# A change to a kernel

A Trainium2 kernel in Tile for eight cores. Each change is traced through the code before it is run; then its result is given, and at the end why.

## The inputs

From the reference program:

~~~python
D_MODEL = 1024
BATCH = 1
SEQ = 1024
DEPTH = 2
HEAD_DIM = 64
ROPE_THETA = 10000.0
EPS = 1e-6
N_MIXERS = 2
DIL_GROUPS = ((128, 1), (512, 4), (2048, 16))
N_DIL_GROUPS = len(DIL_GROUPS)
DIL_HEADS = D_MODEL // HEAD_DIM
DIL_WIDTH = DIL_HEADS * HEAD_DIM
DIL_IN = 3 * N_DIL_GROUPS * DIL_WIDTH + DIL_WIDTH
DIFF_HEADS = D_MODEL // HEAD_DIM // 2
DIFF_QK_DIM = HEAD_DIM
DIFF_V_DIM = 2 * HEAD_DIM
DIFF_WIDTH = DIFF_HEADS * DIFF_V_DIM
DIFF_QK_WIDTH = 2 * DIFF_HEADS * DIFF_QK_DIM
DIFF_IN = 2 * DIFF_QK_WIDTH + 2 * DIFF_WIDTH
Q_BLOCK = 128
N_DIL_LAYERS = (DEPTH + 1) // 2
N_DIFF_LAYERS = DEPTH // 2
kernel_name = "hybrid_dilated_diff_attention_trunk"
_drawn_inputs = setup_float32
def setup_float32(seed: int = 0) -> dict:
    key = jax.random.key(0)
    ks = jax.random.split(key, 12)
    f32 = jnp.float32
    x = jax.random.normal(ks[0], (BATCH, SEQ, D_MODEL), f32)
    norm_pre = 1.0 + 0.05 * jax.random.normal(ks[1], (DEPTH, D_MODEL), f32)
    norm_post = 1.0 + 0.05 * jax.random.normal(ks[2], (DEPTH, D_MODEL), f32)
    dil_w_in = jax.random.normal(ks[3], (N_DIL_LAYERS, D_MODEL, DIL_IN), f32) * D_MODEL ** -0.5
    dil_w_out = jax.random.normal(ks[4], (N_DIL_LAYERS, DIL_WIDTH, D_MODEL), f32) * DIL_WIDTH ** -0.5
    diff_w_in = jax.random.normal(ks[5], (N_DIFF_LAYERS, D_MODEL, DIFF_IN), f32) * D_MODEL ** -0.5
    diff_w_out = jax.random.normal(ks[6], (N_DIFF_LAYERS, DIFF_WIDTH, D_MODEL), f32) * DIFF_WIDTH ** -0.5
    diff_lambda_q1 = 0.1 * jax.random.normal(ks[7], (N_DIFF_LAYERS, DIFF_QK_DIM), f32)
    diff_lambda_k1 = 0.1 * jax.random.normal(ks[8], (N_DIFF_LAYERS, DIFF_QK_DIM), f32)
    diff_lambda_q2 = 0.1 * jax.random.normal(ks[9], (N_DIFF_LAYERS, DIFF_QK_DIM), f32)
    diff_lambda_k2 = 0.1 * jax.random.normal(ks[10], (N_DIFF_LAYERS, DIFF_QK_DIM), f32)
    diff_subln = 1.0 + 0.05 * jax.random.normal(ks[11], (N_DIFF_LAYERS, DIFF_V_DIM), f32)
    return {"x": x, "norm_pre": norm_pre, "norm_post": norm_post,
            "dil_w_in": dil_w_in, "dil_w_out": dil_w_out,
            "diff_w_in": diff_w_in, "diff_w_out": diff_w_out,
            "diff_lambda_q1": diff_lambda_q1, "diff_lambda_k1": diff_lambda_k1,
            "diff_lambda_q2": diff_lambda_q2, "diff_lambda_k2": diff_lambda_k2,
            "diff_subln": diff_subln}
def setup_float32(seed=0):
    import zlib
    import numpy as np
    out = dict(_drawn_inputs(seed))
    spreads = {}
    factors = {'diff_lambda_q2': 23.962,
     'diff_lambda_k2': 46.168,
     'diff_lambda_q1': 8.0,
     'diff_lambda_k1': 8.0}
    for name, (base, spread) in spreads.items():
        noise = np.random.default_rng([zlib.crc32(name.encode()), seed]).standard_normal(out[name].shape)
        drawn = base * np.exp(spread * noise) if base else spread * noise
        out[name] = __import__('jax').numpy.asarray(drawn.astype(out[name].dtype))
    for name, factor in factors.items():
        out[name] = (out[name] * factor).astype(out[name].dtype)
    return out
def setup_inputs():
    return {k: jnp.asarray(v).astype(jnp.bfloat16) for k, v in setup_float32(0).items()}
~~~

## The kernel

This version passes the check below.

~~~python
import heapq
import math
import numpy as np
import ml_dtypes
import concourse.bass as bass
from concourse import mybir
BF = mybir.dt.bfloat16
F32 = mybir.dt.float32
AF = mybir.ActivationFunctionType
ALU = mybir.AluOpType
EPS = 1e-6
GROUPS = [list(range(8))]
LAMBDA_INIT = 0.8 - 0.6 * math.exp(-0.3)
SCALE = 0.125
SQ_MAX = 1.845e19
MS_MAX = 3.4028235e38 / 256.0
def input_shard_spec():
    return {}
def _tables():
    f = 10000.0 ** (-np.arange(0, 64, 2, dtype=np.float32) / 64.0)
    pos = np.arange(1024, dtype=np.float32)
    ang = (f[:, None] * pos[None, :]).astype(np.float32)
    p = np.arange(128)
    cos = np.cos(ang)[p % 32]
    sin = np.sin(ang)[p % 32] * np.where((p % 64) < 32, -1.0, 1.0)[:, None]
    rope = np.stack([cos, sin], 1)
    own = np.zeros((8, 128, 2, 128), np.float32)
    for c in range(8):
        tok = np.concatenate([256 * q + 32 * c + np.arange(32) for q in range(4)])
        own[c] = rope[:, :, tok]
    k = p[:, None]
    q = p[None, :]
    m = np.zeros((128, 4, 128), np.float32)
    m[:, 0] = k <= q
    m[:, 1] = k >= q
    m[:, 2] = (k % 4 == q % 4) & (k // 4 <= q // 4)
    m[:, 3] = k % 4 == q % 4
    ident = np.eye(128, dtype=np.float32)
    swap = np.zeros((128, 128), np.float32)
    swap[p, p ^ 32] = 1.0
    fold = ((k % 32) == (q % 32)).astype(np.float32)
    sel = np.zeros((4, 128), np.float32)
    sel[p // 32, p] = 1.0
    hl = np.zeros((8, 4, 128), np.float32)
    for b in range(4):
        hl[b, b] = hl[4 + b, b] = 1.0
    return rope, own, m, ident, swap, fold, sel, hl
class Net:
    def __init__(self, tc, ins, out):
        self.tc, self.nc, self.ins, self.out = tc, tc.nc, ins, out
        self.now, self.queue, self.seq, self.busy, self.done = 0.0, [], 0, False, set()
    def defer(self, delay, fn, *args):
        self.seq += 1
        heapq.heappush(self.queue, (self.now + delay, self.seq, fn, args))
    def pop(self):
        due, _, fn, args = heapq.heappop(self.queue)
        self.now = max(self.now, due)
        self.busy = True
        fn(*args)
        self.busy = False
    def tick(self, us):
        self.now += us
        if not self.busy:
            while self.queue and self.queue[0][0] <= self.now:
                self.pop()
    def need(self, key):
        assert not self.busy
        while key not in self.done:
            self.pop()
    def flush(self):
        while self.queue:
            self.pop()
    def rstd(self, src_ap, n, tag):
        nc, sm = self.nc, self.small
        v = sm.tile([128, n], F32, tag="rs_v" + tag, bufs=2, name="rs_v")
        self.rstd_ins = nc.vector.tensor_scalar_add(v[:], src_ap, EPS)
        r = sm.tile([128, n], F32, tag="rs_r" + tag, bufs=2, name="rs_r")
        nc.gpsimd.tensor_tensor(r[:], v[:], self.mhalf[:, 0:n], op=ALU.pow)
        return r
    def pt_tile(self, shape, name):
        return self.big.tile(shape, BF, tag="pT", bufs=12, name=name)
    def slot(self, name):
        return self.big.tile([128, 1024], BF, tag="U", bufs=42, name=name)
    def pj(self):
        return self.ps.tile([128, 512], F32, tag="pj", bufs=6, name="pj")
    def pjb(self, shape):
        return self.ps.tile(shape, BF, tag="pj", bufs=6, name="pjb")
    def prologue(self):
        nc, tc, ins = self.nc, self.tc, self.ins
        rope, own, m, ident, swap, fold, sel, hl = _tables()
        b16 = ml_dtypes.bfloat16
        con, big = self.con, self.big
        t = lambda a, n: nc.inline_tensor(np.ascontiguousarray(a), name=n)
        d_rope = t(rope.reshape(128, 2048).astype(b16), "c_rope")
        d_own = t(own.reshape(1024, 256).astype(b16), "c_own")
        d_mask = t(m.reshape(128, 512).astype(b16), "c_mask")
        d_idsw = t(np.concatenate([ident, swap], 1).astype(b16), "c_idsw")
        d_fold = t(fold.astype(np.float32), "c_fold")
        d_sel = t(sel.astype(b16), "c_sel")
        d_hl = t(hl.reshape(8, 512).astype(b16), "c_hl")
        self.x = [None] * 8
        xv = ins["x"][0].rearrange("(t p) d -> p t d", p=128)
        def load_x(tt):
            self.x[tt] = self.slot("x%d" % tt)
            nc.sync.dma_start(self.x[tt][:], xv[:, tt, :])
        load_x(0)
        self.idsw = con.tile([128, 256], BF, name="idsw")
        self.ident, self.swap = self.idsw[:, 0:128], self.idsw[:, 128:256]
        nc.sync.dma_start(self.idsw[:], d_idsw[:])
        load_x(1)
        rows = con.tile([8, 128], BF, name="rows")
        self.hl = con.tile([8, 4, 128], BF, name="hl")
        nc.sync.dma_start(rows[0:8, :], ins["norm_pre"][0].rearrange("(k p) -> k p", p=128))
        pid = nc.sync.partition_id()
        self.w0 = {}
        wv = ins["dil_w_in"][0].rearrange("(k p) c -> p k c", p=128)
        colbase = {"gate": 9216}
        for g in range(3):
            colbase["q%d" % g] = 1024 * g
            colbase["k%d" % g] = 3072 + 1024 * g
            colbase["v%d" % g] = 6144 + 1024 * g
        def load_w0(name):
            w = self.slot("w0" + name)[:].rearrange("p (k c) -> p k c", k=8)
            self.w0[name] = w
            nc.sync.dma_start(w, wv[:, :, bass.ds(pid * 128 + colbase[name], 128)])
        load_x(2)
        load_x(3)
        load_w0("v0")
        nc.sync.dma_start(self.hl[:], d_hl[:].rearrange("k (b e) -> k b e", b=4))
        load_w0("k0")
        self.rope = con.tile([128, 2, 1024], BF, name="rope")
        nc.sync.dma_start(self.rope[:, :, 0:512], d_rope[:].rearrange("p (a t) -> p a t", a=2)[:, :, 0:512])
        load_w0("q0")
        self.mask = con.tile([128, 4, 128], BF, name="mask")
        nc.sync.dma_start(self.mask[:], d_mask[:].rearrange("p (a t) -> p a t", a=4))
        for n in ("v1", "k1", "q1", "v2"):
            load_w0(n)
        load_x(4)
        load_x(5)
        load_w0("k2")
        load_x(6)
        load_w0("q2")
        load_x(7)
        load_w0("gate")
        nc.sync.dma_start(self.rope[:, :, 512:1024], d_rope[:].rearrange("p (a t) -> p a t", a=2)[:, :, 512:1024])
        row1 = con.tile([1, 128], BF, name="row1")
        nc.sync.dma_start(row1[:], ins["diff_subln"][0:1, :])
        self.row1 = row1
        self.own = con.tile([128, 2, 128], BF, name="own")
        nc.sync.dma_start(self.own[:], d_own[bass.ds(pid * 128, 128), :].rearrange("p (a t) -> p a t", a=2))
        self.xr = con.tile([128, 4, 256], BF, name="xr")
        xo = ins["x"][0].rearrange("(q c t) (j e) -> c j t q e", q=4, c=8, t=32, j=4)
        for j in range(4):
            nc.sync.dma_start(self.xr[32 * j:32 * j + 32], xo[bass.ds(pid, 1), j, :, :, :].rearrange("o t q e -> (o t) q e"))
        brow = con.tile([4, 3, 256], BF, name="brow")
        for i, v in enumerate((ins["norm_post"][0], ins["norm_pre"][1], ins["norm_post"][1])):
            nc.sync.dma_start(brow[:, i, :], v.rearrange("(j e) -> j e", j=4))
        sel_t = con.tile([4, 128], BF, name="sel")
        nc.sync.dma_start(sel_t[:], d_sel[:])
        self.fold = con.tile([128, 128], F32, name="fold")
        nc.sync.dma_start(self.fold[:], d_fold[:])
        lrow = con.tile([1, 4, 64], BF, name="lrow")
        for i, n in enumerate(("diff_lambda_q1", "diff_lambda_k1", "diff_lambda_q2", "diff_lambda_k2")):
            nc.sync.dma_start(lrow[:, i, :], ins[n][0:1, :])
        wov = ins["dil_w_out"][0].rearrange("(k p) c -> p k c", p=128)
        self.wo0 = []
        for r in range(8):
            self.wo0.append(self.slot("wo0_%d" % r))
            nc.sync.dma_start(self.wo0[r][:], wov[:, r, :])
        self.ones = con.tile([1, 128], BF, name="ones")
        nc.vector.memset(self.ones[:], 1.0)
        self.mhalf = con.tile([128, 4], F32, name="mhalf")
        nc.gpsimd.memset(self.mhalf[:], -0.5)
        self.one = con.tile([1, 1], F32, name="one")
        nc.vector.memset(self.one[:], 1.0)
        self.ones64 = con.tile([128, 64], BF, name="ones64")
        nc.vector.memset(self.ones64[:], 1.0)
        pt = self.pjb([128, 8])
        nc.tensor.transpose(pt[:], rows[:], self.ident[0:8, 0:8])
        g0 = con.tile([128, 8], BF, name="g0")
        nc.vector.tensor_copy(g0[:], pt[:])
        self.g0 = self.pt_tile([128, 8, 128], "g0x")
        nc.gpsimd.tensor_copy(self.g0[:], g0[:].unsqueeze(2).to_broadcast([128, 8, 128]))
        self.brow, self.sel_t, self.lrow = brow, sel_t, lrow
    def load_l1(self, part):
        nc, ins, big = self.nc, self.ins, self.big
        w1v = ins["diff_w_in"][0].rearrange("(k p) c -> p k c", p=128)
        wo1v = ins["diff_w_out"][0].rearrange("(k p) c -> p k c", p=128)
        for n in part:
            src, base = (wo1v, 0) if n == "o" else (w1v, {"k": 1024, "q": 0, "v": 2048, "g": 3072}[n])
            self.w1[n] = []
            if n in "go":
                half = big.tile([128, 4, 1024], BF, tag="T", bufs=2, name="w1t" + n)
                nc.sync.dma_start(half[:, 0:2, :], src[:, 0:2, base:base + 1024])
                nc.sync.dma_start(half[:, 2:4, :], src[:, 2:4, base:base + 1024])
                self.w1[n] = [half[:, k, :] for k in range(4)]
            for k in range(len(self.w1[n]), 8):
                w = self.slot("w1%s%d" % (n, k))
                nc.sync.dma_start(w[:], src[:, k, base:base + 1024])
                self.w1[n].append(w[:])
    def late_consts(self):
        nc, con = self.nc, self.con
        self.gb = con.tile([128, 3, 256], BF, name="gb")
        for i, w in ((0, 2), (2, 1)):
            p = self.pj()
            nc.tensor.matmul(p[:, 0:256 * w], self.sel_t[:], self.brow[:, i:i + w, :].rearrange("p a e -> p (a e)"), start=True, stop=True)
            nc.scalar.copy(self.gb[:, i:i + w, :].rearrange("p a e -> p (a e)"), p[:, 0:256 * w])
        p = self.pj()
        nc.tensor.matmul(p[:, 0:256], self.ones[:], self.lrow[:].rearrange("p a e -> p (a e)"), start=True, stop=True)
        lv = self.work.tile([128, 4, 64], F32, tag="f2", bufs=2, name="lv")
        nc.vector.tensor_copy(lv[:].rearrange("p a e -> p (a e)"), p[:, 0:256])
        ls = con.tile([128, 2], F32, name="ls")
        lj = self.work.tile([128, 64], F32, tag="ot", bufs=3, name="lj")
        for i in range(2):
            nc.vector.scalar_tensor_tensor(lj[:], lv[:, 2 * i, :], 1.0, lv[:, 2 * i + 1, :], op0=ALU.mult, op1=ALU.mult, accum_out=ls[:, i:i + 1])
        pt = self.pjb([128, 1])
        nc.tensor.transpose(pt[:], self.row1[:], self.ident[0:1, 0:1])
        self.sub = con.tile([128, 1], F32, name="sub")
        nc.vector.tensor_scalar_mul(self.sub[:], pt[:], 0.5 * 0.5 ** 0.5 * (1.0 - LAMBDA_INIT))
        le = con.tile([128, 2], F32, name="le")
        nc.scalar.activation(le[:], ls[:], AF.Exp)
        self.nlam = con.tile([128, 1], F32, name="nlam")
        nc.vector.scalar_tensor_tensor(self.nlam[:], le[:, 1:2], -LAMBDA_INIT, le[:, 0:1], op0=ALU.add, op1=ALU.subtract)
    def norm_x(self, tt):
        nc = self.nc
        h, b = tt // 4, tt % 4
        x = self.x[tt][:]
        junk = self.work.tile([128, 1024], BF, tag="junkx", bufs=1, name="junk")
        ms = self.msx[h][:, b:b + 1]
        nc.scalar.activation(junk[:], x, AF.Square, scale=1.0 / 32.0, accum_out=ms)
    def norm_r(self, h):
        nc, sm = self.nc, self.small
        r = self.rt[h]
        v = sm.tile([128, 4], F32, tag="rxv", bufs=2, name="rxv")
        nc.vector.tensor_scalar_add(v[:], self.msx[h][:], EPS)
        nc.gpsimd.tensor_tensor(r[:, 0:4], v[:], self.mhalf[:, 0:4], op=ALU.pow)
        hl = sm.tile([128, 8], BF, tag="rhl", bufs=2, name="rhl")
        nc.vector.tensor_copy(hl[:, 0:4], r[:, 0:4])
        nc.vector.tensor_tensor(hl[:, 4:8], r[:, 0:4], hl[:, 0:4], op=ALU.subtract)
        def bcast():
            pt = self.pjb([8, 128])
            nc.tensor.transpose(pt[:], hl[:], self.ident)
            rT = sm.tile([8, 128], BF, tag="rT", bufs=2, name="rT")
            nc.vector.tensor_copy(rT[:], pt[:])
            self.tick(0.1)
            self.defer(0.8, spread, rT)
        def spread(rT):
            p = self.pj()
            for b in range(4):
                nc.tensor.matmul(p[:, 128 * b:128 * b + 128], self.hl[:, b, :], rT[:], start=True, stop=True)
            t = self.rope[:, :, 512 * h:512 * h + 512]
            with self.tc.high_priority():
                nc.vector.tensor_tensor(t, t, p[:].unsqueeze(1).to_broadcast([128, 2, 512]), op=ALU.mult)
            self.done.add("spread%d" % h)
            rb = self.rb[h] = self.work.tile([128, 512], F32, tag="rb", bufs=1, name="rb")
            nc.scalar.copy(rb[:], p[:])
            self.tick(0.3)
            self.defer(1.4, perm, rb)
        def perm(rb):
            pp = self.pj()
            for b in range(4):
                nc.tensor.matmul(pp[:, b:b + 1], rb[0:1, :].rearrange("p (i r) -> p r i", r=4)[:, b, :], self.one[:], start=True, stop=True)
            nc.vector.tensor_copy(r[:, 4:8], pp[:, 0:4])
            self.done.add("perm%d" % h)
            self.tick(0.2)
        self.defer(1.9 if h == 0 else 3.0, bcast)
    def fold_g0(self, name, eng):
        w = self.w0[name]
        eng.tensor_tensor(w, w, self.g0[:], op=ALU.mult)
    def norm_xt(self, tt):
        nc = self.nc
        h, b = tt // 4, tt % 4
        pt = self.pjb([128, 8, 128])
        for k in range(8):
            nc.tensor.transpose(pt[:, k, :], self.x[tt][:, 128 * k:128 * k + 128], self.ident)
        dst = self.uT[h][:, :, 128 * b:128 * b + 128]
        if tt in (0, 2, 3, 5, 7):
            nc.vector.tensor_copy(dst, pt[:])
        else:
            nc.scalar.copy(dst, pt[:])
        self.tick(0.53)
    def cols(self, g, ap, b):
        if g == 0:
            return ap[:, 128 * b:128 * b + 128]
        return ap.rearrange("p (i r) -> p r i", r=4)[:, b, :]
    def proj_v(self, h, g, pre=None):
        nc = self.nc
        p = self.pj()
        for b in range(4):
            if pre is not None:
                pre(b)
            for k in range(8):
                nc.tensor.matmul(p[:, 128 * b:128 * b + 128], self.cols(g, self.uT[h][:, k, :], b), self.w0["v%d" % g][:, k, :], start=(k == 0), stop=(k == 7))
            if b < 3:
                self.tick(0.48)
        assert g == 0 or "perm%d" % h in self.done
        r = self.rt[h][:, 0:4] if g == 0 else self.rt[h][:, 4:8]
        nc.vector.tensor_tensor(self.v0[h][g][:], p[:].rearrange("p (b e) -> p b e", b=4), r.unsqueeze(2).to_broadcast([128, 4, 128]), op=ALU.mult)
        self.tick(0.48)
    def rope_apply(self, dst, psum, cos, sin, view, after=None):
        nc = self.nc
        sb = self.work.tile([128, 512], BF, tag="rp_sb", bufs=2, name="rp_sb")
        nc.scalar.copy(sb[:], psum[:])
        t1 = self.work.tile([128, 512], BF, tag="rp_t1", bufs=2, name="rp_t1")
        nc.vector.tensor_tensor(view(t1[:]), view(sb[:]), cos, op=ALU.mult)
        def fin():
            pr = self.pj()
            nc.tensor.matmul(pr[:], self.swap, sb[:], start=True, stop=True)
            t2 = self.work.tile([128, 512], BF, tag="rp_t2", bufs=2, name="rp_t2")
            nc.vector.tensor_tensor(view(t2[:]), view(pr[:]), sin, op=ALU.mult)
            nc.vector.tensor_tensor(dst, t1[:], t2[:], op=ALU.add)
            self.tick(0.22)
            if after is not None:
                after()
        self.defer(1.0, fin)
    def proj_qk(self, h, n, g, after=None):
        nc = self.nc
        p = self.pj()
        for k in range(8):
            nc.tensor.matmul(p[:], self.w0["%s%d" % (n, g)][:, k, :], self.uT[h][:, k, :], start=(k == 0), stop=(k == 7))
            if k % 2 == 1 and k < 7:
                self.tick(0.43)
        assert "spread%d" % h in self.done
        s = slice(512 * h, 512 * h + 512)
        dst = (self.q0 if n == "q" else self.k0)[h][g]
        self.rope_apply(dst, p, self.rope[:, 0, s], self.rope[:, 1, s], lambda a: a, after)
        self.tick(0.43)
    def proj_gate(self, h):
        nc = self.nc
        p = self.pj()
        for k in range(8):
            nc.tensor.matmul(p[:], self.w0["gate"][:, k, :], self.uT[h][:, k, :], start=(k == 0), stop=(k == 7))
            if k % 2 == 1 and k < 7:
                self.tick(0.43)
        t = self.work.tile([128, 512], F32, tag="f2", bufs=2, name="gt0")
        nc.vector.tensor_tensor(t[:], p[:], self.rb[h][:], op=ALU.mult)
        self.sg0[h] = self.silu2(t[:], [128, 512], "sg0")
        self.tick(0.43)
    def silu2(self, p, shape, tag):
        nc = self.nc
        th = self.work.tile([128, 512], BF, tag="th", bufs=2, name="th")
        nc.scalar.activation(th[:], p, AF.Tanh, scale=0.5)
        sg = self.work.tile(shape, BF, tag=tag, bufs=2, name="sg")
        nc.vector.scalar_tensor_tensor(sg[:], th[:], 1.0, p, op0=ALU.add, op1=ALU.mult)
        return sg
    def att0_unit(self, h, g, kind, after=None):
        nc = self.nc
        prev = kind == "prev"
        bs = [b for b in range(4) if not (prev and g == 0 and h == 0 and b == 0)]
        lo = 128 * bs[0]
        sc = [self.pj(), self.pj()]
        def key(b):
            if not prev:
                return h, b
            if g == 0:
                return (h, b - 1) if b else (h - 1, 3)
            return h - 1, b
        for b in bs:
            kh, kb = key(b)
            for hh in range(2):
                r = slice(64 * hh, 64 * hh + 64)
                nc.tensor.matmul(sc[hh][:, 128 * b:128 * b + 128], self.cols(g, self.k0[kh][g][r, :], kb), self.cols(g, self.q0[h][g][r, :], b), start=True, stop=True)
        pT = self.pt_tile([128, 2, 512], "pT")
        for hh in range(2):
            nc.scalar.activation(pT[:, hh, lo:], sc[hh][:, lo:], AF.Exp, scale=SCALE)
        mi = (2 if g == 2 else 0) + (1 if prev else 0)
        for hh in range(2):
            v = pT[:, hh, lo:].rearrange("p (b e) -> p b e", e=128)
            nc.vector.tensor_tensor(v, v, self.mask[:, mi:mi + 1, :].to_broadcast([128, len(bs), 128]), op=ALU.mult)
        first = g == 0 and not prev
        last = g == 2 and (prev or h == 0)
        self.tick(0.55)
        def pv():
            if first:
                self.ov[h] = [self.ps.tile([128, 512], F32, tag="ov", bufs=2, name="ov%d" % i) for i in range(2)]
            num, den = self.ov[h]
            for b in bs:
                kh, kb = key(b)
                for o, lhs in ((num, lambda hh: self.v0[kh][g][:, kb, 64 * hh:64 * hh + 64]), (den, lambda hh: self.ones64[:])):
                    for hh in range(2):
                        nc.tensor.matmul(self.cols(g, o[64 * hh:64 * hh + 64, :], b), lhs(hh), pT[:, hh, 128 * b:128 * b + 128], start=first and b == 0, stop=last and b == 3, tile_position=(0, 64 * hh))
            self.tick(0.55)
            if last:
                self.l0_fin(h)
        self.defer(2.4, pv)
    def l0_att(self, h, g):
        def run():
            self.att0_unit(h, g, "own")
            if g == 0 or h == 1:
                self.defer(1.0, self.att0_unit, h, g, "prev")
        self.defer(1.6, run)
    def l0_fin(self, h):
        with self.tc.high_priority():
            self.l0_fin_(h)
        self.defer(4.7 if h else 14.0, self.mid, h)
    def l0_fin_(self, h):
        nc, tc = self.nc, self.tc
        yt = self.work.tile([128, 512], BF, tag="yt", bufs=1, name="yt")
        den = self.work.tile([128, 512], F32, tag="f2", bufs=2, name="den")
        rc = self.small.tile([128, 16], F32, tag="rc", bufs=2, name="rc")
        rec = self.work.tile([128, 512], F32, tag="f2", bufs=2, name="rec")
        blk = lambda a: a.rearrange("p (c j) -> p c j", j=32)
        num, dn = self.ov[h]
        nc.vector.transpose(den[:], dn[:])
        nc.vector.reciprocal(rc[:], blk(den[:])[:, :, 0])
        nc.vector.transpose(blk(rec[:]), rc[:].unsqueeze(2).to_broadcast([128, 16, 32]))
        nc.vector.scalar_tensor_tensor(yt[:], num[:], 0.5, rec[:], op0=ALU.mult, op1=ALU.mult)
        ys = self.work.tile([128, 8, 64], BF, tag="ys", bufs=1, name="ys")
        tv = lambda a: a.rearrange("w (p s t) -> w p s t", p=2, s=8)
        nc.vector.tensor_tensor(ys[:].rearrange("w s (p t) -> w p s t", p=2), tv(yt[:]), tv(self.sg0[h][:]), op=ALU.mult)
        ya = self.ya[h]
        with tc.collective(replica_groups=GROUPS, shared_outs=[ya[:]], sems=1) as cc:
            inc = cc.remote_dma_broadcast_einops(ya[:], ys[:], remote_sem=cc.sems[0], rearrange="R P S F -> S P R F")
            cc.wait_inc(cc.sems[0], inc, acquire=[ya[:]])
    def mean_sq(self, aps, tag, delay, then, side=None):
        nc, tc = self.nc, self.tc
        n = len(aps)
        ss = self.small.tile([128, n], F32, tag="ss" + tag, bufs=2, name="ss")
        with tc.high_priority():
            for i, a in enumerate(aps):
                junk = self.work.tile([128, 256], BF, tag="junk", bufs=2, name="junkq")
                nc.scalar.activation(junk[:], a, AF.Square, scale=1.0 / 32.0, accum_out=ss[:, i:i + 1])
        def fin():
            with tc.high_priority():
                pf = self.pj()
                nc.tensor.matmul(pf[:, 0:n], self.fold[:], ss[:], start=True, stop=True)
                r = self.rstd(pf[:, 0:n], n, tag)
                if side is not None:
                    with tc.issue_after(self.rstd_ins.ins):
                        side()
                self.tick(0.15)
                then(r)
        self.defer(delay, fin)
    def outproj(self, lhs, wo, po, width):
        nc = self.nc
        for r in range(8):
            for j in range(4):
                nc.tensor.matmul(po[32 * j:32 * j + 32, :], lhs(r), wo[r][:, 256 * j:256 * j + 256], start=(r == 0), stop=(r == 7), tile_position=(0, 32 * j))
    def mid(self, h):
        nc, tc = self.nc, self.tc
        po = self.pj()
        for q in range(2):
            self.outproj(lambda r: self.ya[h][:, r, 32 * q:32 * q + 32], self.wo0, po[:, 256 * q:256 * q + 256], 256)
            self.tick(1.1)
        h1 = self.h1[h]
        g3 = lambda i: self.gb[:, i:i + 1, :].to_broadcast([128, 2, 256])
        u = self.work.tile([128, 2, 256], BF, tag="u1", bufs=1, name="u1")
        pt = {}
        def post(r):
            for q in range(2):
                nc.vector.scalar_tensor_tensor(h1[:, q, :], pg[:, q, :], r[:, q:q + 1], self.xr[:, 2 * h + q, :], op0=ALU.mult, op1=ALU.add)
            hg = self.work.tile([128, 2, 256], F32, tag="f2", bufs=2, name="hg")
            self.mean_sq([h1[:, 0, :], h1[:, 1, :]], "m", 2.6, lambda r: pre(r, hg),
                         side=lambda: nc.vector.tensor_tensor(hg[:], h1[:], g3(1), op=ALU.mult))
            self.done.add("fold2_%d" % h)
        def pre(r, hg):
            nc.vector.tensor_scalar_mul(u[:, 0, :], hg[:, 0, :], r[:, 0:1])
            nc.scalar.mul(u[:, 1, :], hg[:, 1, :], r[:, 1:2])
            self.done.add("fold3_%d" % h)
            self.defer(1.6, trans)
        def trans():
            pt = self.pjb([128, 4, 128])
            for q in range(2):
                for c in range(2):
                    nc.tensor.transpose(pt[:, 2 * q + c, :], u[:, q, 128 * c:128 * c + 128], self.ident)
            with tc.high_priority():
                nc.vector.tensor_copy(self.u1T[h][:], pt[:].rearrange("p (q c) (j t) -> p q c j t", q=2, j=4))
            self.tick(0.3)
            self.done.add("u1T%d" % h)
        pg = self.work.tile([128, 2, 256], F32, tag="f2", bufs=2, name="pg")
        self.mean_sq([po[:, 0:256], po[:, 256:512]], "m", 1.2, post,
                     side=lambda: nc.vector.tensor_tensor(pg[:], po[:].rearrange("p (q e) -> p q e", q=2), g3(0), op=ALU.mult))
    def l1_chunk(self, h, n):
        nc = self.nc
        p = self.pj()
        for m in range(8):
            for k in range(8):
                nc.tensor.matmul(p[:, 64 * m:64 * m + 64], self.w1[n][k][:, 128 * m:128 * m + 128], self.u1T[h][:, :, k % 2, k // 2, :], start=(k == 0), stop=(k == 7))
            if m < 7:
                self.tick(0.27)
        return p
    def l1_proj(self, h, order):
        nc = self.nc
        v3 = lambda a: a.rearrange("p (m t) -> p m t", m=8)
        own = lambda i: self.own[:, i:i + 1, 64 * h:64 * h + 64].to_broadcast([128, 8, 64])
        for n in order:
            p = self.l1_chunk(h, n)
            if n == "g":
                continue
            src = self.work.tile([128, 8, 64], BF, tag="src" + n, bufs=1, name="src" + n)
            flat = src[:].rearrange("p m t -> p (m t)")
            if n == "v":
                nc.scalar.copy(flat, p[:])
                self.l1_send(h, n, src)
            else:
                self.rope_apply(flat, p, own(0), own(1), v3, after=lambda n=n, src=src: self.l1_send(h, n, src))
            self.tick(0.27)
    def l1_send(self, h, n, src):
        tc = self.tc
        dst = {"k": self.kT, "q": self.qT, "v": self.vT}[n][h]
        with tc.collective(replica_groups=GROUPS, shared_outs=[dst[:]], sems=1) as cc:
            inc = cc.remote_dma_broadcast_einops(dst[:], src[:], remote_sem=cc.sems[0], rearrange="R P S (q t) -> S P q R t", sizes={"q": 2})
            cc.wait_inc(cc.sems[0], inc, acquire=[dst[:]])
        self.defer(4.0 if n == "v" else 4.6, self.done.add, n + "T%d" % h)
    def l1_gate(self, h):
        p = self.l1_chunk(h, "g")
        self.sg1[h] = self.silu2(p[:], [128, 512], "sg1")
        self.tick(0.27)
    def tile1(self, ap, b):
        return ap.rearrange("d q r t -> d (q r t)")[:, 128 * b:128 * b + 128]
    def l1_vt(self, h):
        nc = self.nc
        pt = self.pjb([128, 4, 128])
        for b in range(4):
            nc.tensor.transpose(pt[:, b, :], self.tile1(self.vT[h], b), self.ident)
        nc.vector.tensor_copy(self.v1[:, 4 * h:4 * h + 4, 0:128], pt[:])
        self.tick(0.3)
    def l1_scores(self, h, kt):
        nc = self.nc
        b0 = max(0, kt - 4 * h)
        kh, kb = kt // 4, kt % 4
        sc = [self.pj(), self.pj()]
        qv = self.qT[h][:].rearrange("d q r t -> d (q r t)")
        lo = 128 * b0
        for s in range(2):
            r = slice(64 * s, 64 * s + 64)
            nc.tensor.matmul(sc[s][:, lo:], self.tile1(self.kT[kh][r], kb), qv[r, lo:], start=True, stop=True)
        pT = self.pt_tile([128, 2, 512], "p1T")
        lo = 128 * b0
        for s in range(2):
            nc.scalar.activation(pT[:, s, lo:], sc[s][:, lo:], AF.Exp, scale=SCALE)
        if kt >= 4 * h:
            v = pT[:, :, lo:lo + 128]
            nc.vector.tensor_tensor(v, v, self.mask[:, 0:1, :].to_broadcast([128, 2, 128]), op=ALU.mult)
        self.p1[h][kt] = pT
        self.tick(0.3)
    def l1_pv(self, h, b, pTs, pc):
        nc = self.nc
        o = self.ps.tile([128, 2, 256], F32, tag="ov", bufs=2, name="oq")
        n = 4 * h + b + 1
        for s in range(2):
            for kt in range(n):
                nc.tensor.matmul(o[:, s, 0:129], pTs[kt][:, s, 128 * b:128 * b + 128], self.v1[:, kt, 0:129], start=(kt == 0), stop=(kt == n - 1))
        self.tick(0.14 * n)
        sm, wk = self.small, self.work
        with self.tc.high_priority(None if h else 0):
            r = sm.tile([128, 2], F32, tag="r1", bufs=3, name="r1")
            nc.vector.reciprocal(r[:], o[:, :, 128:129].rearrange("p s e -> p (s e)"))
            rl = sm.tile([128, 1], F32, tag="rl", bufs=3, name="rl")
            nc.vector.tensor_tensor(rl[:], r[:, 1:2], self.nlam[:], op=ALU.mult)
            t = wk.tile([128, 128], F32, tag="ot", bufs=3, name="ot")
            nc.scalar.mul(t[:], o[:, 0, 0:128], r[:, 0:1])
            od = wk.tile([128, 128], F32, tag="od", bufs=3, name="od")
            nc.vector.scalar_tensor_tensor(od[:], o[:, 1, 0:128], rl[:], t[:], op0=ALU.mult, op1=ALU.add)
            nc.vector.tensor_scalar(od[:], od[:], SQ_MAX, -SQ_MAX, op0=ALU.min, op1=ALU.max)
            ms = sm.tile([128, 1], F32, tag="oms", bufs=3, name="oms")
            junk = wk.tile([128, 128], BF, tag="junk", bufs=2, name="junko")
            nc.scalar.activation(junk[:], od[:], AF.Square, scale=1.0 / 16.0, accum_out=ms[:])
        self.defer(1.6, self.l1_nrm, h, pc, od, ms)
    def l1_nrm(self, h, pc, od, ms):
        nc, sm, wk = self.nc, self.small, self.work
        with self.tc.high_priority(None if h else 0):
            r0 = sm.tile([128, 1], F32, tag="or0", bufs=3, name="or0")
            v = sm.tile([128, 1], F32, tag="orv", bufs=3, name="orv")
            nc.vector.tensor_scalar_add(v[:], ms[:], 0.5 * EPS)
            nc.gpsimd.tensor_tensor(r0[:], v[:], self.mhalf[:, 0:1], op=ALU.pow)
            lt = sm.tile([128, 1], F32, tag="olt", bufs=3, name="olt")
            nc.vector.tensor_scalar(lt[:], ms[:], MS_MAX, None, op0=ALU.is_lt)
            ob = wk.tile([128, 128], BF, tag="ob", bufs=3, name="ob")
            nc.vector.tensor_scalar(ob[:], od[:], r0[:], lt[:], op0=ALU.mult, op1=ALU.mult)
        self.obs[pc].append(ob)
        if len(self.obs[pc]) == 2:
            self.defer(1.1, self.exchange, h, pc)
    def piece(self, h, b):
        self.l1_pv(h, b, self.p1[h], 2 * h + b // 2)
    def exchange(self, h, pc):
        nc, tc = self.nc, self.tc
        with tc.high_priority(None if h else 0):
            pt = self.pjb([128, 2, 128])
            for i in range(2):
                nc.tensor.transpose(pt[:, i, :], self.obs[pc][i][:], self.ident)
            ysrc = self.work.tile([128, 8, 32], BF, tag="ys1", bufs=2, name="ys1")
            nc.vector.tensor_scalar_mul(ysrc[:].rearrange("p s t -> p (s t)"), pt[:].rearrange("p a e -> p (a e)"), self.sub[:])
            y3 = self.y3[pc]
            with tc.collective(replica_groups=GROUPS, shared_outs=[y3[:]], sems=1) as cc:
                inc = cc.remote_dma_broadcast_einops(y3[:], ysrc[:], remote_sem=cc.sems[0], rearrange="R P S F -> S P R F")
                cc.wait_inc(cc.sems[0], inc, acquire=[y3[:]])
        self.tick(0.15)
        if h == 1:
            self.defer(2.4, self.piece_out, h, pc % 2)
        else:
            self.done.add("y3%d" % pc)
    def piece_out(self, h, q):
        nc, tc = self.nc, self.tc
        pc = 2 * h + q
        yg = self.work.tile([128, 8, 32], BF, tag="yg", bufs=2, name="yg")
        nc.vector.tensor_tensor(yg[:], self.y3[pc][:], self.sg1[h][:].rearrange("p (m t) -> p m t", m=8)[:, :, 32 * q:32 * q + 32], op=ALU.mult)
        po = self.pj()
        self.outproj(lambda r: yg[:, r, :], self.w1["o"], po[:, 0:256], 256)
        self.tick(0.9)
        f = self.work.tile([128, 256], F32, tag="fin", bufs=1, name="fin")
        def fin(r):
            fo = self.work.tile([128, 256], BF, tag="fo", bufs=2, name="fo")
            nc.vector.scalar_tensor_tensor(fo[:], f[:], r[:], self.h1[h][:, q, :], op0=ALU.mult, op1=ALU.add)
            gt = self.big.tile([128, 8, 256], BF, tag="gt", bufs=2, name="gt")[:]
            with tc.collective(replica_groups=GROUPS, shared_outs=[gt], sems=1) as cc:
                inc = cc.remote_dma_broadcast_einops(gt, fo[:], remote_sem=cc.sems[0], repeat="R P F -> S P R F")
                cc.wait_inc(cc.sems[0], inc, acquire=[gt])
            ov = self.out[0].rearrange("(q r t) (j e) -> q j t r e", q=4, r=8, j=4)
            for j in range(4):
                nc.sync.dma_start(ov[pc, j], gt[32 * j:32 * j + 32])
        self.mean_sq([po[:, 0:256]], "p", 0.8, fin, side=lambda: nc.vector.tensor_tensor(f[:], po[:, 0:256], self.gb[:, 2, :], op=ALU.mult))
    def run(self):
        tc, nc = self.tc, self.nc
        with tc.sbuf_pool(name="con", bufs=1) as con, tc.sbuf_pool(name="big", bufs=1) as big, \
                tc.sbuf_pool(name="work", bufs=2) as work, tc.sbuf_pool(name="small", bufs=4) as small, \
                tc.psum_pool(name="ps", bufs=1) as ps:
            self.con, self.big, self.work, self.small, self.ps = con, big, work, small, ps
            self.prologue()
            H = range(2)
            self.uT = [big.tile([128, 8, 512], BF, tag="T", bufs=2, name="uT%d" % h) for h in H]
            self.w1, self.rb = {}, [None, None]
            self.msx = [con.tile([128, 4], F32, name="msx%d" % h) for h in H]
            self.rt = [con.tile([128, 8], F32, name="rt%d" % h) for h in H]
            self.qk0 = [[self.pt_tile([128, 2, 512], "qk%d_%d" % (h, g)) for g in range(3)] for h in H]
            self.k0 = [[t[:, 0, :] for t in r] for r in self.qk0]
            self.q0 = [[t[:, 1, :] for t in r] for r in self.qk0]
            self.v0 = [[con.tile([128, 4, 128], BF, name="v%d_%d" % (h, g)) for g in range(3)] for h in H]
            self.ya = [big.tile([128, 8, 64], BF, name="ya%d" % h) for h in H]
            self.h1 = [big.tile([128, 2, 256], F32, name="h1%d" % h) for h in H]
            self.u1T = [big.tile([128, 2, 2, 4, 32], BF, name="u1T%d" % h) for h in H]
            self.kT = [big.tile([128, 2, 8, 32], BF, name="kT%d" % h) for h in H]
            self.qT = [big.tile([128, 2, 8, 32], BF, name="qT%d" % h) for h in H]
            self.vT = [big.tile([128, 2, 8, 32], BF, name="vT%d" % h) for h in H]
            self.v1 = big.tile([128, 8, 130], BF, name="v1")
            self.y3 = [big.tile([128, 8, 32], BF, name="y3%d" % i) for i in range(4)]
            self.obs = [[] for _ in range(4)]
            self.sg1, self.sg0, self.ov, self.p1 = [None, None], [None, None], [None, None], [{}, {}]
            nc.vector.memset(self.v1[:, :, 128:130], 1.0)
            with tc.manual_schedule(engines={mybir.EngineType.PE, mybir.EngineType.Pool}):
                self.program()
    def program(self):
        nc = self.nc
        for tt in range(4):
            self.norm_x(tt)
            self.norm_xt(tt)
            if tt == 1:
                self.fold_g0("v0", nc.vector)
        self.fold_g0("k0", nc.vector)
        self.fold_g0("q0", nc.vector)
        self.norm_r(0)
        for n in ("v1", "k1", "q1", "v2", "k2", "q2", "gate"):
            self.fold_g0(n, nc.gpsimd if n in ("q1", "k2", "gate") else nc.vector)
        for h in range(2):
            for g in range(3):
                self.proj_v(h, g)
                self.proj_qk(h, "k", g)
                self.proj_qk(h, "q", g, after=lambda h=h, g=g: self.l0_att(h, g))
                if h == 0 and g > 0:
                    for tt in (2 * g + 2, 2 * g + 3):
                        self.norm_x(tt)
                        self.defer(3.0 + (tt % 2), self.norm_xt, tt)
                    if g == 2:
                        self.norm_r(1)
            self.proj_gate(h)
            if h == 0:
                self.late_consts()
                self.load_l1("kqvgo")
        self.need("u1T0")
        self.l1_proj(0, "vkq")
        self.need("fold2_1")
        self.l1_gate(0)
        self.need("fold3_1")
        self.l1_scores(0, 0)
        self.l1_vt(0)
        self.l1_scores(0, 1)
        self.need("u1T1")
        self.l1_proj(1, "q")
        self.l1_scores(0, 2)
        self.l1_proj(1, "k")
        self.l1_scores(0, 3)
        for b in range(4):
            self.piece(0, b)
        self.l1_proj(1, "v")
        for kt in range(8):
            self.defer(0.9 * kt if kt < 5 else 1.8 + 0.55 * kt, self.l1_scores, 1, kt)
        self.defer(3.0, self.l1_vt, 1)
        for b, t in enumerate((5.6, 6.2, 7.0, 7.6)):
            self.defer(t, self.piece, 1, b)
        self.defer(0.5, self.piece_out, 0, 0)
        self.defer(1.6, self.piece_out, 0, 1)
        self.l1_gate(1)
        self.flush()
def kernel(tc, ins, outs):
    Net(tc, ins, outs[0]).run()
~~~

## The check

Each version is built for the chip and then run in the instruction-level simulator with its race detector on. The run must end, and the outputs must be finite and agree with the reference within bounds. A version can fail by a data race, a semaphore race, a deadlock, NaN or inf, wrong values, a read of memory that it has not written, or a refusal by the build. The simulator fills memory that was never written with NaN and refuses most reads of bytes that still belong to an earlier tile. Tile gives a tile its slot at its first write; tiles of one tag take their slots in the order in which the code first writes them, while other ready work may be reordered; a deadlock over slots is found when the kernel is built.

## Change 1, to the kernel above

~~~diff
--- before.py
+++ after.py
@@ -210,7 +210,7 @@
         lv = self.work.tile([128, 4, 64], F32, tag="f2", bufs=2, name="lv")
         nc.vector.tensor_copy(lv[:].rearrange("p a e -> p (a e)"), p[:, 0:256])
         ls = con.tile([128, 2], F32, name="ls")
-        lj = self.work.tile([128, 64], F32, tag="ot", bufs=3, name="lj")
+        lj = self.work.tile([128, 64], F32, tag="ot", bufs=2, name="lj")
         for i in range(2):
             nc.vector.scalar_tensor_tensor(lj[:], lv[:, 2 * i, :], 1.0, lv[:, 2 * i + 1, :], op0=ALU.mult, op1=ALU.mult, accum_out=ls[:, i:i + 1])
         pt = self.pjb([128, 1])
@@ -548,25 +548,25 @@
             nc.vector.reciprocal(r[:], o[:, :, 128:129].rearrange("p s e -> p (s e)"))
             rl = sm.tile([128, 1], F32, tag="rl", bufs=3, name="rl")
             nc.vector.tensor_tensor(rl[:], r[:, 1:2], self.nlam[:], op=ALU.mult)
-            t = wk.tile([128, 128], F32, tag="ot", bufs=3, name="ot")
+            t = wk.tile([128, 128], F32, tag="ot", bufs=2, name="ot")
             nc.scalar.mul(t[:], o[:, 0, 0:128], r[:, 0:1])
-            od = wk.tile([128, 128], F32, tag="od", bufs=3, name="od")
+            od = wk.tile([128, 128], F32, tag="od", bufs=4, name="od")
             nc.vector.scalar_tensor_tensor(od[:], o[:, 1, 0:128], rl[:], t[:], op0=ALU.mult, op1=ALU.add)
             nc.vector.tensor_scalar(od[:], od[:], SQ_MAX, -SQ_MAX, op0=ALU.min, op1=ALU.max)
-            ms = sm.tile([128, 1], F32, tag="oms", bufs=3, name="oms")
+            ms = sm.tile([128, 1], F32, tag="oms", bufs=4, name="oms")
             junk = wk.tile([128, 128], BF, tag="junk", bufs=2, name="junko")
             nc.scalar.activation(junk[:], od[:], AF.Square, scale=1.0 / 16.0, accum_out=ms[:])
         self.defer(1.6, self.l1_nrm, h, pc, od, ms)
     def l1_nrm(self, h, pc, od, ms):
         nc, sm, wk = self.nc, self.small, self.work
         with self.tc.high_priority(None if h else 0):
-            r0 = sm.tile([128, 1], F32, tag="or0", bufs=3, name="or0")
-            v = sm.tile([128, 1], F32, tag="orv", bufs=3, name="orv")
+            r0 = sm.tile([128, 1], F32, tag="or0", bufs=4, name="or0")
+            v = sm.tile([128, 1], F32, tag="orv", bufs=4, name="orv")
             nc.vector.tensor_scalar_add(v[:], ms[:], 0.5 * EPS)
             nc.gpsimd.tensor_tensor(r0[:], v[:], self.mhalf[:, 0:1], op=ALU.pow)
-            lt = sm.tile([128, 1], F32, tag="olt", bufs=3, name="olt")
+            lt = sm.tile([128, 1], F32, tag="olt", bufs=4, name="olt")
             nc.vector.tensor_scalar(lt[:], ms[:], MS_MAX, None, op0=ALU.is_lt)
-            ob = wk.tile([128, 128], BF, tag="ob", bufs=3, name="ob")
+            ob = wk.tile([128, 128], BF, tag="ob", bufs=4, name="ob")
             nc.vector.tensor_scalar(ob[:], od[:], r0[:], lt[:], op0=ALU.mult, op1=ALU.mult)
         self.obs[pc].append(ob)
         if len(self.obs[pc]) == 2:
@@ -637,7 +637,7 @@
             self.obs = [[] for _ in range(4)]
             self.sg1, self.sg0, self.ov, self.p1 = [None, None], [None, None], [None, None], [{}, {}]
             nc.vector.memset(self.v1[:, :, 128:130], 1.0)
-            with tc.manual_schedule(engines={mybir.EngineType.PE, mybir.EngineType.Pool}):
+            with tc.manual_schedule(engines={mybir.EngineType.PE, mybir.EngineType.Pool, mybir.EngineType.DVE}):
                 self.program()
     def program(self):
         nc = self.nc
~~~

### Trace

1. Hunks in order.
   - `late_consts`: tag `ot` for `lj` goes from 3 to 2 buffers.
   - `l1_pv`: `ot` 3 to 2, `od` 3 to 4, `oms` 3 to 4.
   - `l1_nrm`: `or0`, `orv`, `olt`, `ob` 3 to 4.
   - `run`: `manual_schedule` gains `EngineType.DVE`, so VectorE work traced in `program()` keeps code order, as PE and Pool already do.
   - No shape, index, operand or semaphore line changes.

2. What can a fixed VectorE order break? A VectorE first write waiting for a slot now holds back every later VectorE instruction. If the slot's old tile has its last VectorE reader later in code, that is a cycle. The test for each tag is therefore how many tiles are live in code order at a first write. `busy` stops nested pops, so a callback is contiguous. Only main-level calls are interrupted, at their `tick`s.

3. `od` and `oms`, h = 0. `l1_pv` ticks `0.14 * n` with n = 1..4, then writes `od`, then defers `l1_nrm` by 1.6. Take od0 at time 0. Then od1 is at 0.28, od2 at 0.70, od3 at 1.26. The first `l1_nrm` is due at 1.6, so four `od` and four `ms` are live before it. Three buffers would close a cycle under the new order. Four hold them.

4. `od`, h = 1. Pieces are due at 5.6, 6.2, 7.0, 7.6 and tick 0.70, 0.84, 0.98, 1.12. Without other delays the first `od` falls at 6.3 and its `l1_nrm` is due at 7.9. The piece due at 7.6 pops before that, so four are live again. Are h = 0's four released by then? Their `l1_nrm` calls fall due by 1.6 after od3. `l1_proj(1, "v")` alone ticks 2.16, and the h = 1 pieces come 5.6 later. The count stays at four.

5. `ob`. For h = 0 the norms are near 1.6, 1.88, 2.30 and 2.86. `exchange` for piece 0 is near 2.98, so four `ob` are live, which fits four. For h = 1 a piece group also has only four, and h = 0's exchanges come earlier. `or0`, `orv` and `olt` are written and read inside one `l1_nrm`, so extra slots do no harm.

6. `ot` at 2. `t` is written by `nc.scalar.mul` and its only reader is the next `scalar_tensor_tensor`. `lj` lives inside `late_consts`. At most one is live in code order.

7. `rp_t1`, 2 buffers. It is written in `rope_apply` and read in `fin`, deferred 1.0. In `proj_qk` the next `rope_apply` comes after 0.43 + 3 × 0.43 = 1.72. In `l1_proj` the gap is 0.27 + 7 × 0.27 = 2.16. From the q of h = 1 to its k there are 0.27, a 0.3 score tick and 1.89. `fin` always pops between, so one is live. `rp_sb` follows the same count; `rp_t2` lives inside `fin`.

8. `f2`, 2 buffers, looks worst: `gt0`, `lv`, `den`, `rec`, `hg`, `pg`. Can `pg` or `hg` be held across a callback? Each `tile()` is early, but the first write is `side()` inside `mean_sq`'s `fin`, and `then(r)` reads it in that same callback. A slot is taken at the first write. `den` and `rec` are two tiles inside `l0_fin_`; `gt0` is consumed by `silu2` before its tick. Two suffice. `fin` with one buffer has the same form through `side`.

9. Single-buffer tags.
   - `rb`: `spread(1)` is due at least 3.8 after `norm_r(1)`. Were it to land inside `proj_gate(0)`, its VectorE multiply needs only `p`; the blocked one is the ScalarE copy, and rb0 is already written, so VectorE still reaches the `gt0` multiply.
   - `u1`: written in `pre`, read in `trans` 1.6 later. `mid(1)` follows `l0_fin(1)` by 4.7, which puts `pre(1)` after `trans(0)`.
   - `yt`, `ys`, `srck`, `srcq`: readers follow in the same function or through a send, and the two uses are far apart.

10. PSUM `pj`, 6 banks. PE waits on VectorE evacuation, so the live count matters. Held across callbacks are one main tile and `po` from `mid` or `piece_out`, at most two at once. A callback adds at most two (`sc`) or one. That is five. `ov`: `l0_fin(0)` comes from the last `pv` of h = 0, before the first `pv` of h = 1, which is a whole projection group later. `l1_pv` reads `oq` in its own body.

11. `pT`, 12 slots. `g0x` is finished by the folds. Six `qk` tiles stay live, and attention units live 2.4, two or three at a time. For layer 1 there are 4 + 8 = 12 tiles, after layer 0's readers.

12. Other waits. `norm_r(1)` waits on ScalarE `norm_x` and the x loads, none needing later VectorE work. The folds wait on weight loads; x, `w0` and `wo0` use 26 of 42 `U` slots. `issue_after` points at `rstd_ins`, earlier in code. Collectives are traced in the same order on all eight cores, with each send before its reader.

13. Space, bytes per partition, padded to 32.
   - big: 86016 + 24576 + 16384 + 8192 + 2048 + 4096 + 2048 + 6144 + 2080 + 2048 = 153632.
   - con: 14816 for constants and statistics, plus 6144 for `v0` = 20960.
   - work: 35840, with `ot` 1024, `od` 2048, `ob` 1024.
   - small: 38 × 32 + 512 + 128 = 1856.
   - Total 212288. The Trainium skill, on its SBUF page, gives about 208 KiB usable. The margin is about 500; growth was 384 (`od` +512, `ot` −512, `ob` +256, four small slots +128). It fits, narrowly.

14. Weighing. No tag that VectorE writes first has more tiles live in code order than buffers, so every VectorE instruction likely depends only on earlier code. The riskiest access is the fourth `od` write before the first `l1_nrm`, closed by `tag="od", bufs=4`. Remaining risks are the thin space margin and how `high_priority` acts on a manually ordered engine, which the printed lines do not show; PE and Pool work already sits inside such blocks. The forecast is a pass; a slot deadlock would be the next likeliest result.

Verdict before the run: it passes the check (chance of passing: 82 in 100).

### Result

The version passed the check.

## Why change 1 passed

A near version deadlocked:

~~~text
concourse.bass_interp.DeadlockException: Deadlock detected!
Tile od_2046 (needed by I-2047, InstTensorScalarPtr from kernel.py::554) is waiting for a slot of tag 'od' (without tag= or offset=, a tile's tag is its name) of pool 'work' (bufs=3); all of that tag's slots are held by od_1980, od_1997, od_2025.
If the tiles on a line above must be live at the same time, raise bufs= for their tag or give some of them another tag.
Core 0, ins I-2048, InstTensorScalarPtr from kernel.py::555 deadlocked waiting for instruction I-2047, InstTensorScalarPtr from kernel.py::554 to complete in instruction I-2048
[cut]
~~~

From that version to this one (the hunks that bear on the fault; one other is left out):

~~~diff
--- before.py
+++ after.py
@@ -549,10 +549,10 @@
             rl = sm.tile([128, 1], F32, tag="rl", bufs=3, name="rl")
             nc.vector.tensor_tensor(rl[:], r[:, 1:2], self.nlam[:], op=ALU.mult)
-            t = wk.tile([128, 128], F32, tag="ot", bufs=3, name="ot")
+            t = wk.tile([128, 128], F32, tag="ot", bufs=2, name="ot")
             nc.scalar.mul(t[:], o[:, 0, 0:128], r[:, 0:1])
-            od = wk.tile([128, 128], F32, tag="od", bufs=3, name="od")
+            od = wk.tile([128, 128], F32, tag="od", bufs=4, name="od")
             nc.vector.scalar_tensor_tensor(od[:], o[:, 1, 0:128], rl[:], t[:], op0=ALU.mult, op1=ALU.add)
             nc.vector.tensor_scalar(od[:], od[:], SQ_MAX, -SQ_MAX, op0=ALU.min, op1=ALU.max)
-            ms = sm.tile([128, 1], F32, tag="oms", bufs=3, name="oms")
+            ms = sm.tile([128, 1], F32, tag="oms", bufs=4, name="oms")
             junk = wk.tile([128, 128], BF, tag="junk", bufs=2, name="junko")
             nc.scalar.activation(junk[:], od[:], AF.Square, scale=1.0 / 16.0, accum_out=ms[:])
@@ -561,11 +561,11 @@
         nc, sm, wk = self.nc, self.small, self.work
         with self.tc.high_priority(None if h else 0):
-            r0 = sm.tile([128, 1], F32, tag="or0", bufs=3, name="or0")
-            v = sm.tile([128, 1], F32, tag="orv", bufs=3, name="orv")
+            r0 = sm.tile([128, 1], F32, tag="or0", bufs=4, name="or0")
+            v = sm.tile([128, 1], F32, tag="orv", bufs=4, name="orv")
             nc.vector.tensor_scalar_add(v[:], ms[:], 0.5 * EPS)
             nc.gpsimd.tensor_tensor(r0[:], v[:], self.mhalf[:, 0:1], op=ALU.pow)
-            lt = sm.tile([128, 1], F32, tag="olt", bufs=3, name="olt")
+            lt = sm.tile([128, 1], F32, tag="olt", bufs=4, name="olt")
             nc.vector.tensor_scalar(lt[:], ms[:], MS_MAX, None, op0=ALU.is_lt)
-            ob = wk.tile([128, 128], BF, tag="ob", bufs=3, name="ob")
+            ob = wk.tile([128, 128], BF, tag="ob", bufs=4, name="ob")
             nc.vector.tensor_scalar(ob[:], od[:], r0[:], lt[:], op0=ALU.mult, op1=ALU.mult)
         self.obs[pc].append(ob)
~~~

With `mybir.EngineType.DVE` in `manual_schedule`, VectorE instructions keep the order in which the code issues them. A first write that waits for a slot then holds back every later VectorE instruction, including the readers that would free the slot.

The tightest place is `l1_pv`. It writes `od` and `ms`, then runs `self.defer(1.6, self.l1_nrm, h, pc, od, ms)`. The last VectorE reader of `od` is the `ob` line in `l1_nrm`. In the h = 0 loop `self.piece(0, b)` issues the fourth `od` before the first `l1_nrm` is due, so four tiles are live in code order. `bufs=4` on `od` holds them.

The near version had `bufs=3` there. Its message names that state: `od_2046` waits for a slot of tag `od` held by `od_1980, od_1997, od_2025`, and I-2048 (line 555 of the near version, the `SQ_MAX` clamp on the same tile) waits behind I-2047. That the readers freeing `od_1980` stand behind I-2047 in VectorE order follows from the code; the message does not print that link.

`oms` also has four tiles live there, but its first write is the `accum_out` of a ScalarE activation, and ScalarE is not in the manual order: a wait for that slot does not by itself hold back the VectorE readers, so its fourth slot is not shown to be needed. `ob` also reaches four before the first `exchange`. The near run stopped at `od`, so three slots for either alone were not run.

On a chip. No chip run of this version is shown, and a pass in the simulator leaves that open.

The trace in hindsight. The forecast was right. Step 3 decided it: four `od` tiles precede the first `l1_nrm`, and the near version's message confirms that three slots deadlock. Step 3's times are too early: the rope `fin` deferred by `l1_proj(1, "k")` falls due inside the third piece's tick and adds 0.22, so od2 is at 0.92 and od3 at 1.48, still before 1.6. Step 5's third and fourth norms move with them to 2.52 and 3.08, and the first `exchange` falls due near 3.12, so its count of four `ob` stands. Step 3's cycle with three buffers holds for `od` but is not shown for `ms`, which ScalarE writes first. Step 12's "26 of 42 `U` slots" is right: 8 x, 10 `w0` and 8 `wo0` make 26. Step 10's "at most two at once" and step 11's "two or three at a time" were estimates, not hand-run counts. Step 13's total was printed from sums whose `work` and constant terms were not itemised. The pass settles these doubts for the build: the slots suffice, the space fits, and `high_priority` works with VectorE in manual order.

To carry over. When an engine is put under a manual order, count for each tag the tiles first written on that engine before the oldest tile's last reader in code order, following deferred callbacks by their due times, and compare that count with `bufs`.
